# Filler matmuls in the tensor engine's first steps of the attention phase

A Trainium2 kernel in raw Bass, reviewed for correctness before it was run.

## The reference

~~~python
import math
import jax, jax.numpy as jnp
from jax import lax
import numpy as np
D_MODEL = 1024
BATCH = 1
SEQ = 2048
DEPTH = 2
N_MIXERS = 2
N_GLA = (DEPTH + 1) // 2
N_POOL = DEPTH // 2
GLA_HEADS = 4
GLA_KD = D_MODEL // 2
GLA_VD = D_MODEL
GLA_DK = GLA_KD // GLA_HEADS
GLA_DV = GLA_VD // GLA_HEADS
GLA_GATE_RANK = 16
GLA_GATE_NORMALIZER = 16.0
GLA_CHUNK = 64
GLA_IN = 2 * GLA_KD + 2 * GLA_VD + GLA_GATE_RANK
POOL_EXPAND = 2
POOL_WIDTH = POOL_EXPAND * D_MODEL
POOL_WINDOWS = (2, 4, 8, 16)
POOL_GROUPS = len(POOL_WINDOWS)
POOL_GW = POOL_WIDTH // POOL_GROUPS
DEEPNORM_ALPHA = (2.0 * DEPTH) ** 0.25
DEEPNORM_BETA = (8.0 * DEPTH) ** -0.25
LN_EPS = 1e-5
RMS_EPS = 1e-6
kernel_name = "gla_pool_interleaved_deepnorm"
def _layernorm(x, g, b):
    xf = x.astype(jnp.float32)
    mu = jnp.mean(xf, axis=-1, keepdims=True)
    var = jnp.mean(jnp.square(xf - mu), axis=-1, keepdims=True)
    y = (xf - mu) * lax.rsqrt(var + LN_EPS) * g.astype(jnp.float32) + b.astype(jnp.float32)
    return y.astype(x.dtype)
def _gla_mixer(x, w_in, w_gk, b_gk, norm_w, w_out):
    B, T, _ = x.shape
    nc = T // GLA_CHUNK
    h = (x @ w_in).astype(jnp.float32)
    q, k, v, g, lr = jnp.split(
        h, [GLA_KD, 2 * GLA_KD, 2 * GLA_KD + GLA_VD, 2 * GLA_KD + 2 * GLA_VD], axis=-1)
    gk = jax.nn.log_sigmoid(lr @ w_gk.astype(jnp.float32) + b_gk.astype(jnp.float32))
    gk = gk / GLA_GATE_NORMALIZER
    def heads(t, dh):
        return t.reshape(B, nc, GLA_CHUNK, GLA_HEADS, dh).transpose(0, 3, 1, 2, 4)
    q = heads(q, GLA_DK) * (GLA_DK ** -0.5)
    k = heads(k, GLA_DK)
    v = heads(v, GLA_DV)
    gk = heads(gk, GLA_DK)
    bcum = jnp.cumsum(gk, axis=-2)
    b_last = bcum[..., -1:, :]
    qe = q * jnp.exp(bcum)
    ke = k * jnp.exp(-bcum)
    kd = k * jnp.exp(b_last - bcum)
    mask = jnp.tril(jnp.ones((GLA_CHUNK, GLA_CHUNK), dtype=bool))
    scores = jnp.einsum('bhncd,bhnsd->bhncs', qe, ke)
    scores = jnp.where(mask, scores, 0.0)
    o_intra = jnp.einsum('bhncs,bhnsv->bhncv', scores, v)
    kv = jnp.einsum('bhncd,bhncv->bhndv', kd, v)
    decay = jnp.exp(b_last[..., 0, :])
    def step(S, inp):
        dec, kvc = inp
        return dec[..., None] * S + kvc, S
    S0 = jnp.zeros((B, GLA_HEADS, GLA_DK, GLA_DV), jnp.float32)
    _, S_prev = lax.scan(step, S0, (jnp.moveaxis(decay, 2, 0), jnp.moveaxis(kv, 2, 0)))
    S_prev = jnp.moveaxis(S_prev, 0, 2)
    o = o_intra + jnp.einsum('bhncd,bhndv->bhncv', qe, S_prev)
    o = o.transpose(0, 2, 3, 1, 4).reshape(B, T, GLA_HEADS, GLA_DV)
    o = o * lax.rsqrt(jnp.mean(jnp.square(o), axis=-1, keepdims=True) + RMS_EPS)
    o = o * norm_w.astype(jnp.float32)
    o = o.reshape(B, T, GLA_VD) * jax.nn.silu(g)
    return o.astype(x.dtype) @ w_out
def _pool_mixer(x, w_in, w_grp, b_grp, scale, w_out):
    B, T, _ = x.shape
    h = x @ w_in
    u, z = jnp.split(h, [POOL_WIDTH], axis=-1)
    u = u.astype(jnp.float32).reshape(B, T, POOL_GROUPS, POOL_GW)
    cs = jnp.cumsum(u, axis=1)
    pos = jnp.arange(1, T + 1, dtype=jnp.float32)
    pooled = []
    for gi, w in enumerate(POOL_WINDOWS):
        cs_g = cs[:, :, gi]
        lag = jnp.pad(cs_g, ((0, 0), (w, 0), (0, 0)))[:, :T]
        cnt = jnp.minimum(pos, float(w))[None, :, None]
        pooled.append((cs_g - lag) / cnt)
    p = jnp.stack(pooled, axis=2) - u
    m = jnp.einsum('btgc,gcd->btgd', p, w_grp.astype(jnp.float32)) + b_grp.astype(jnp.float32)
    m = m.reshape(B, T, POOL_WIDTH) * scale.astype(jnp.float32)
    y = m * jax.nn.silu(z.astype(jnp.float32))
    return y.astype(x.dtype) @ w_out
def setup_inputs(seed: int = 0) -> dict:
    key = jax.random.key(seed)
    ks = jax.random.split(key, 16)
    f32 = jnp.float32
    nrm = lambda k, s, sc: (jax.random.normal(k, s, f32) * sc)
    return {
        "x": jax.random.normal(ks[0], (BATCH, SEQ, D_MODEL), f32),
        "gla_w_in": nrm(ks[1], (N_GLA, D_MODEL, GLA_IN), D_MODEL ** -0.5),
        "gla_w_gk": nrm(ks[2], (N_GLA, GLA_GATE_RANK, GLA_KD), GLA_GATE_RANK ** -0.5),
        "gla_b_gk": nrm(ks[3], (N_GLA, GLA_KD), 0.02),
        "gla_norm_w": 1.0 + nrm(ks[4], (N_GLA, GLA_DV), 0.02),
        "gla_w_out": nrm(ks[5], (N_GLA, GLA_VD, D_MODEL), GLA_VD ** -0.5 * DEEPNORM_BETA),
        "pool_w_in": nrm(ks[6], (N_POOL, D_MODEL, 2 * POOL_WIDTH), D_MODEL ** -0.5),
        "pool_w_grp": nrm(ks[7], (N_POOL, POOL_GROUPS, POOL_GW, POOL_GW), POOL_GW ** -0.5),
        "pool_b_grp": nrm(ks[8], (N_POOL, POOL_GROUPS, POOL_GW), 0.02),
        "pool_scale": 1.0 + nrm(ks[9], (N_POOL, POOL_WIDTH), 0.02),
        "pool_w_out": nrm(ks[10], (N_POOL, POOL_WIDTH, D_MODEL), POOL_WIDTH ** -0.5 * DEEPNORM_BETA),
        "ln_g": 1.0 + nrm(ks[11], (DEPTH, D_MODEL), 0.02),
        "ln_b": nrm(ks[12], (DEPTH, D_MODEL), 0.02),
    }
def reference(x, gla_w_in, gla_w_gk, gla_b_gk, gla_norm_w, gla_w_out,
              pool_w_in, pool_w_grp, pool_b_grp, pool_scale, pool_w_out, ln_g, ln_b):
    for i in range(DEPTH):
        j = i // N_MIXERS
        if i % N_MIXERS == 0:
            y = _gla_mixer(x, gla_w_in[j], gla_w_gk[j], gla_b_gk[j], gla_norm_w[j], gla_w_out[j])
        else:
            y = _pool_mixer(x, pool_w_in[j], pool_w_grp[j], pool_b_grp[j], pool_scale[j], pool_w_out[j])
        x = _layernorm(DEEPNORM_ALPHA * x + y, ln_g[i], ln_b[i])
    return x
_drawn_inputs = setup_inputs
def setup_inputs(seed=0):
    import zlib
    import numpy as np
    out = dict(_drawn_inputs(seed))
    spreads = {}
    factors = {'gla_b_gk': 8.0, 'gla_norm_w': 8.0, 'pool_b_grp': 8.0, 'pool_scale': 8.0}
    for name, (base, spread) in spreads.items():
        noise = np.random.default_rng([zlib.crc32(name.encode()), seed]).standard_normal(out[name].shape)
        drawn = base * np.exp(spread * noise) if base else spread * noise
        out[name] = __import__('jax').numpy.asarray(drawn.astype(out[name].dtype))
    for name, factor in factors.items():
        out[name] = (out[name] * factor).astype(out[name].dtype)
    return out
~~~

## The kernel before

This version passed the check below.

Parts that the change does not touch are left out, as marked.

~~~python
import concourse.bass as bass
from concourse import mybir
from contextlib import ExitStack
F32 = mybir.dt.float32
F32R = mybir.dt.float32r
I32 = mybir.dt.int32
ALU = mybir.AluOpType
ACT = mybir.ActivationFunctionType
ds = bass.ds
P = 128
SEQ = 2048
D = 1024
KT = D // P
HEADS = 4
DK = 128
DV = 256
CHUNK = 64
GATE_RANK = 16
GATE_NORMALIZER = 16.0
NT = SEQ // P
BLK = 512
NB = SEQ // BLK
KD = HEADS * DK
VD = HEADS * DV
POOL_W = 2048
WINDOWS = (2, 4, 8, 16)
GROUPS = len(WINDOWS)
GW = POOL_W // GROUPS
GT = GW // P
MT = POOL_W // P
PAD = max(WINDOWS)
ALPHA = 4.0 ** 0.25
LN_EPS = 1e-5
RMS_EPS = 1e-6
SBUF_START, SBUF_END = 16512, 229344
PRODUCTS = 7
HALF_K = KT // 2
ORDER = (1, 5, 6, 2, 7, 3, 4)
DMA = 16
class Program:
    ROWS = 2
    QKV_LOADS = 5
    def __init__(self, nc, ctx, a):
        self.nc, self.at, self.a = nc, SBUF_START, a
        sems = lambda name, n: [ctx.enter_context(nc.semaphore(f"{name}{i}")) for i in range(n)]
        self.ps = ctx.enter_context(nc.psum_tensor("banks", [P, 8, BLK], F32))
        scratch = lambda name, shape: nc.dram_tensor(name, shape, F32).ap()
# ... lines 48 to 65 left out
        self.mix_at = self.at
        self.mean_w = self.place("mean_w", [P, P], F32R)
        self.mask = self.place("mask", [P, HEADS, P])
        self.keep_at = self.at
# ... lines 70 to 159 left out
def split_product(nc, out, a_hi, a_lo, b_hi, b_lo, first, last):
    nc.tensor.matmul(out, a_hi, b_hi, start=first, stop=False, skip_group_check=True)
    nc.tensor.matmul(out, a_hi, b_lo, start=False, stop=False, skip_group_check=True)
    return nc.tensor.matmul(out, a_lo, b_hi, start=False, stop=last, skip_group_check=True)
def prepare(nc, p, a):
    IN, ROWS = 4, 2
    V_LOADS = {1: (0, 0), 7: (0, BLK), 3: (HALF_K, BLK), 2: (HALF_K, 0)}
    V_LOADS_AT = {6: 1, 8: 7, 11: 3, 14: 2}
    V_PARTS = {1: 4, 7: 8, 5: 12, 3: 12, 6: 16, 2: 16, 4: 16}
    FIRST_PART = 18
    PAIR_AT = 23
    OUT_LAG = 2
# ... lines 172 to 183 left out
    with ExitStack():
        held = []
        def sem(name):
            held.append(nc.alloc_semaphore("p_" + name))
# ... lines 188 to 203 left out
        TILES = GROUPS * KT
        SPLIT_AT = 2
# ... lines 206 to 210 left out
        def constants(dve):
            nc.vector.memset(p.mean_w[:].bitcast(F32), 1.0 / DV)
            nc.vector.memset(p.eps_rms[:], RMS_EPS)
            nc.vector.memset(p.eps_ln[:], LN_EPS)
# ... lines 215 to 221 left out
        with nc.Block() as block:
# ... lines 223 to 281 left out
            def _(pool):
# ... lines 283 to 317 left out
                nc.gpsimd.tensor_tensor(s4[:], a12, s2[:], ALU.subtract)
            @block.tensor
            def _(pe):
                def turn(n):
# ... lines 322 to 324 left out
                    for c in range(GT):
                        last = nc.tensor.transpose(turned_ps[n % 2][:, c * P:(c + 1) * P],
                                                   w_in[n % IN][:, c * P:(c + 1) * P], p.ident[:])
                    last.then_inc(turned, 1)
                def turn_x(t):
# ... lines 330 to 332 left out
                    for k in range(KT):
                        last = nc.tensor.transpose(x_ps[t % 2][:, k, :], rows[t % ROWS][:, k * P:(k + 1) * P],
                                                   p.ident[:])
                    last.then_inc(x_turned, 1)
# ... lines 337 to 412 left out
        for s in held:
            nc.gpsimd.sem_clear(s)
            nc.release_semaphore(s)
def project(nc, p, a):
    V_STEPS = NT // 2
    EPOCH = V_STEPS
    STEPS = 3 * EPOCH
    UNITS = (("g", 0), ("g", 1), ("qk", 0), ("qk", 1), ("g", 2), ("qk", 2), ("qk", 3), ("g", 3))
    STEP_OF = {unit: r for r, unit in enumerate(UNITS)}
    HALF = SEQ // 2
    HALF_CHUNKS = HALF // CHUNK
    POS = {j: n for n, j in enumerate(ORDER)}
    PAIR_ROWS = 2 * GATE_RANK
    RANK_ROWS = 3 * PAIR_ROWS
    GATE_AT = {0: (1, 1), 1: (3, 3), 2: (5, 0), 3: (6, 4)}
    ABS_AT = {0: (1, 1), 1: (3, 3), 2: (5, 0), 3: (6, 4)}
    LN_AT = {0: (1, 2), 1: (3, 4), 2: (5, 1), 3: (6, 5)}
    SUB_AT = {0: (1, 3), 1: (3, 5), 2: (5, 2), 3: (7, -1)}
    SCAN_AT = {0: (1, 5), 1: (4, -1), 2: (5, 4), 3: (7, 0)}
    EXPS_AT = {0: (2, 0), 1: (4, 0), 2: (5, 5), 3: (7, 1)}
    ENDS_AT = {0: (2, 1), 1: (4, 1), 2: (6, -1), 3: (7, 2)}
    ENDS_EXP_AT = {0: (2, 2), 1: (4, 2), 2: (6, 0), 3: (7, 2)}
    Q_AT = {0: (3, -1), 1: (4, 2), 2: (6, -1), 3: (7, 2)}
    KEYS_AT = {0: ((3, -1), (2, 5)), 1: ((4, 3), (4, 4)), 2: ((6, 1), (6, 0)), 3: ((7, 3), (7, 5))}
    TURN_KEYS_AT = {0: (3, 2), 1: (4, 6), 2: (6, 3), 3: (8, 2), 7: (7, 6)}
    COPY_KEYS_AT = {0: (3, 2), 1: (5, -1), 2: (6, 3), 3: (8, 2), 7: (8, -1)}
    GK_PART_AT = {0: (0, 3), 1: (2, 3), 2: (4, 3), 3: (5, 3)}
    SILU_AT = {0: (1, 4), 1: (2, 4), 2: (5, 2), 3: (8, 5)}
    NORM_AT = {0: (2, -1), 1: (3, 1), 2: (6, 2), 3: (9, -1)}
    LATE_P5 = (STEP_OF["qk", 1], STEP_OF["qk", 3])
    LAST = 2 * HEADS - 1
    NATIVE = (5, 6)
    TURN_HI = {0: (0, 3), 1: (0, 4), 2: (0, 5), 3: (1, -1), 4: (1, 0), 5: (1, 3), 6: (1, 5)}
    TURN_LO = {0: (0, 4), 1: (0, 5), 2: (1, -1), 3: (1, 0), 4: (1, 1), 5: (1, 5), 6: (2, 1)}
# ... lines 447 to 489 left out
    def sem(name):
        held.append(nc.alloc_semaphore("h_" + name))
# ... lines 492 to 509 left out
    MAIN, ALT = 0, 1
# ... lines 511 to 558 left out
    CHAINED = 3
    def keys_due(i, n):
        return [(m, o) for o in range(2) for m in due({h: at[o] for h, at in KEYS_AT.items()}, i, n)]
    with nc.Block() as block:
        @block.sync
        def _(sp):
# ... lines 565 to 708 left out
            store_kn(LAST)
        @block.tensor
        def _(pe):
            def free(i, j):
# ... lines 713 to 730 left out
            def product(i, n):
# ... lines 732 to 740 left out
                if n == 0 and i < 2:
                    nc.tensor.matmul(bank(i, 6), w_hi[1][:, 0, :], x_hi[1][:, 0, :], start=True, stop=True)
                free(i, j)
                opens = j in (1, 5)
                for k in range(HALF_K):
                    if native(i, n):
                        last = nc.tensor.matmul(shaped(i, bank(i, j)), w_raw[j][:, k, :], moving(i, x_raw[j], k),
                                                start=opens and k == 0, stop=k == HALF_K - 1, skip_group_check=True)
                        continue
                    last = split_product(nc, shaped(i, bank(i, j)), w_hi[j][:, k, :], w_lo[j][:, k, :],
                                         moving(i, x_hi[j], k), moving(i, x_lo[j], k), opens and k == 0, k == HALF_K - 1)
                last.then_inc(product_mm, 1)
            def rank_rows(i):
# ... lines 754 to 758 left out
                for n, parts in enumerate((((1, 0), (2, HALF_K)), ((1, 0), (5, 0), (3, HALF_K)))):
                    count = 0
                    for j, first in parts:
                        if j in (5, 3):
                            pe.wait_ge(x_lo_done, turns_to(half + 1, POS[j]))
                        for k in range(HALF_K):
                            for x in (x_hi[j], x_lo[j]):
                                count += 1
                                last = nc.tensor.matmul(shaped(i, p.ps[0:RANK_ROWS, 6 + n, :]), rank_w[:, first + k, :],
                                                        moving(i, x, k), start=count == 1,
                                                        stop=count == len(parts) * 2 * HALF_K)
                    last.then_inc(rank_mm, 1)
            def gate_rows(m):
# ... lines 772 to 774 left out
                for n in range(2):
                    nc.tensor.matmul(p.ps[:, 6 + n, :], w_gk[:], rank[:, n * BLK:(n + 1) * BLK], start=True, stop=True
                                     ).then_inc(gk_mm, 1)
            def turn_keys(m):
                for n in range(2):
                    pe.wait_ge(k_done[n], m + 1)
                for n in range(2):
                    for c in range(HALF_K):
                        t = n * HALF_K + c
                        last = nc.tensor.transpose(p.ps[:, 6 + n, c * P:(c + 1) * P], sums[:, t * P:(t + 1) * P], p.ident[:])
                    last.then_inc(turned, 1)
            def turn_x(u):
# ... lines 787 to 789 left out
                for k in range(KT):
                    last = nc.tensor.transpose(p.ps[:, 6 + k // HALF_K, k % HALF_K * P:(k % HALF_K + 1) * P],
                                               rows[:, k * P:(k + 1) * P], p.ident[:])
                last.then_inc(x_turned, 1)
# ... lines 794 to 1207 left out
    for s in held:
        nc.gpsimd.sem_clear(s)
        nc.release_semaphore(s)
def attend_and_norm(nc, p, a, phase):
# ... lines 1212 to 1248 left out
    v_hi0, v_lo0, v_hi1, v_lo1 = (p.place(f"a_v_{n}", [P, VD], F32R) for n in ("hi0", "lo0", "hi1", "lo1"))
    v_hi, v_lo = [v_hi0, v_hi1], [v_lo0, v_lo1]
    p.at = p.out_end
    stage_rows = [p.place("a_stage_rows0", [P, 2, 2 * P])]
# ... lines 1253 to 1256 left out
    sem = lambda name: phase.enter_context(nc.semaphore("a_" + name))
# ... lines 1258 to 1261 left out
    out_stored = p.x1_stored
    (w_hi_done, w_lo_done, zeroed, scored, masked, kv_mm, states, o_mm, squared, summed, rms_mid, rms_done, o_read,
     gated_done, o_hi_done, o_lo_done, y_mm, y_read, stats_done, moments_done, rstd_done, shifted, normed,
     out_done, kv_hi_done, kv_lo_done, sum_hi_done, sum_lo_done) = (
        sem(n) for n in (
            "w_hi_done", "w_lo_done", "zeroed", "scored", "masked", "kv_mm", "states", "o_mm", "squared", "summed",
            "rms_mid", "rms_done", "o_read", "gated_done", "o_hi_done", "o_lo_done", "y_mm", "y_read", "stats_done",
            "moments_done", "rstd_done", "shifted", "normed", "out_done", "kv_hi_done",
            "kv_lo_done", "sum_hi_done", "sum_lo_done"))
    y_early = sem("y_early")
    score_ps = p.ps[:, 0, :]
    o_ps = p.ps[:, 1:3, :].rearrange("p b c -> p (b c)")
    kv_ps = p.ps[:, 3:5, :].rearrange("p b c -> p (b c)")
    sum_ps = p.ps[:, 5, :]
    y_ps = [p.ps[:, 6 + half, :] for half in range(2)]
    LAG, TAIL = 2, 3
    STAGED = NT // 2
    CHUNKS = NT // 2
    def run(engine, step, end):
        for t in range(TAIL + 1):
            step(t, t % 2, min(t, TAIL), t // 2)
        with engine.Fori((TAIL + 1) // 2, STAGED // 2) as pair:
            for s in range(2):
                step(pair * 2 + s, s, TAIL, pair)
        for t in range(STAGED, end):
            step(t, t % 2, TAIL, t // 2, t - STAGED)
    def has(t, lag, behind):
        return lag >= behind and not (isinstance(t, int) and t - behind >= NT)
    def has_next(t):
        return not (isinstance(t, int) and t + 1 >= NT)
    def ends(t):
        return isinstance(t, int) and t >= NT
    def staged(c):
        return c is not None and c < CHUNKS
    def staged_before(c):
        return c is not None and 1 <= c <= CHUNKS
    def sync(sp, load_first, load_second):
        def load_g(t, s):
            sp.dma_start(g[s][:], p.g_tiles[ds(t, 1), :, :].rearrange("o p c -> (o p) c")).then_inc(g_loaded[s], DMA)
        def load_x(t, s):
            sp.dma_start(x[s][:], a["x"][0][ds(t * P, P), :]).then_inc(x_loaded[s], DMA)
        def load_stage_rows(c, pair, kk, r):
            if c:
                sp.wait_ge(st_turned, c * 2 - 1 + r)
            sp.wait_ge(out_stored[kk], (pair - 1) * DMA)
            sp.wait_ge(out_stored[1 - kk], (pair + (kk - 2)) * DMA)
            rows = p.x1[ds((pair + 4 * r - STAGED // 2) * P, P), :].rearrange("p (h c) -> p h c", h=2)
            sp.dma_start(stage_rows[r][:], rows[:, :, kk * 2 * P:(kk + 1) * 2 * P]).then_inc(st_rows[r], DMA)
        for i in range(4):
            first, col = (2 + i % 2) * HALF_K, (HEADS - 1) * 2 + i // 2
            sp.dma_start(p.g_tiles[first:first + HALF_K, :, col * P:(col + 1) * P].rearrange("t p c -> p t c"),
                         p.g_main[:, i, :].rearrange("p (t c) -> p t c", c=P)).then_inc(p.g_stored[0], DMA)
        load_g(0, 0)
        load_g(1, 1)
        load_x(0, 0)
        load_x(1, 1)
        def step(t, s, lag, pair, c=None):
            static = isinstance(t, int)
            if static and t == TAIL:
                for half, n in enumerate((6 * 4, 2 * 4)):
                    sp.wait_ge(p.g_stored[half], n * DMA)
                for tiles_stored, n in ((p.q_stored, 2), (p.k_stored, 4), (p.kn_stored, 2)):
                    sp.wait_ge(tiles_stored, 2 * HEADS * n * DMA)
            if staged(c):
                for r in range(2):
                    load_stage_rows(c, pair, s, r)
            if static and t == NT:
                sp.wait_ge(o_mm, NT)
                sp.wait_ge(kv_mm, NT - 1)
                p.load_pair(sp, p.pair_raw0, GT, 0)
                sp.wait_ge(gated_done, NT - 1)
                load_second(sp)
                sp.wait_ge(st_stored, CHUNKS * PRODUCTS * DMA)
                load_first(sp)
            if lag >= 1 and not (static and t + 1 >= NT):
                sp.wait_ge(gated_done, t)
                load_g(t + 1, 1 - s)
            if has(t, lag, TAIL):
                sp.wait_ge(out_done, (t - TAIL) * 2 + 2)
                sp.dma_start(p.x1[ds((t - TAIL) * P, P), :], out[1 - s][:]).then_inc(out_stored[1 - s], DMA)
            if not (static and t + 2 >= NT):
                sp.wait_ge(o_mm, t + 1)
                p.load_qkv(sp, t + 2, s)
            if lag >= LAG and not (static and t >= NT):
                sp.wait_ge(y_read, (t - LAG) * 2 + 2)
                load_x(t, s)
        def store_last():
            sp.wait_ge(out_done, NT * 2)
            sp.dma_start(p.x1[(NT - 1) * P:NT * P, :], out[1][:]).then_inc(out_stored[1], DMA)
        def y_begun():
            sp.wait_ge(y_early, 1)
        def y_ended():
            sp.wait_ge(y_mm, NT * 2)
        run(sp, step, NT + 2)
        return y_begun, y_ended, store_last
    def tensor(pe):
        def mean(t, c):
            pe.wait_ge(sum_lo_done, t)
            pe.wait_ge(rms_mid, t - 1)
            if staged_before(c):
                pe.wait_ge(st_copied, c * 2)
            nc.tensor.matmul(sum_ps, p.mean_w[:], sum_hi[:], start=True, stop=False)
            nc.tensor.matmul(sum_ps, p.mean_w[:], sum_lo[:], start=False, stop=True).then_inc(summed, 1)
        def y_half(t, s, half, lag, c):
            u = t - LAG
            if half == 0:
                pe.wait_ge(o_lo_done, u + 1)
                pe.wait_ge(w_lo_done, KT)
                pe.wait_ge(y_read, u * 2)
            for kt in range(KT):
                if half == 0 and kt == KT // 4 and has(t, lag, 1):
                    mean(t, c)
                last = split_product(nc, y_ps[half], o_hi[s][:, kt, :], o_lo[s][:, kt, :],
                                     w_hi[:, kt, half * BLK:(half + 1) * BLK],
                                     w_lo[:, kt, half * BLK:(half + 1) * BLK], kt == 0, kt == KT - 1)
            last.then_inc(y_mm, 1)
        def y_last(s):
            pe.wait_ge(o_lo_done, NT)
            for part in range(4):
                for half in range(2):
                    if part == 0:
                        pe.wait_ge(y_read, (NT - 1) * 2 - 1 + half)
                    for kt in range(part * 2, part * 2 + 2):
                        last = split_product(nc, y_ps[half], o_hi[s][:, kt, :], o_lo[s][:, kt, :],
                                             w_hi[:, kt, half * BLK:(half + 1) * BLK],
                                             w_lo[:, kt, half * BLK:(half + 1) * BLK], kt == 0, kt == KT - 1)
                    if part == 3:
                        last.then_inc(y_mm, 1)
                if part == 1:
                    last.then_inc(y_early, 1)
        def turn_stage(t, c, r):
            pe.wait_ge(st_rows[r], (c + 1) * DMA)
            if r:
                pe.wait_ge(st_copied, c * 2 + 1)
            else:
                pe.wait_ge(rms_mid, t)
            for b in range(4):
                last = nc.tensor.transpose(sum_ps[:, b * P:(b + 1) * P], stage_rows[r][:, b // 2, b % 2 * P:(b % 2 + 1) * P],
                                           p.ident[:])
            last.then_inc(st_turned, 1)
        def scores_of(s):
            for h in range(HEADS):
                head = slice(h * P, (h + 1) * P)
                nc.tensor.matmul(score_ps[:, h * P:h * P + CHUNK], k[s][:, head], q[s][:, h, 0:CHUNK],
                                 start=True, stop=True)
                last = nc.tensor.matmul(score_ps[:, h * P + CHUNK:(h + 1) * P], k2[s][:, head],
                                        q[s][:, h, CHUNK:P], start=True, stop=True)
            last.then_inc(scored, 1)
        def kv(s):
            for h in range(HEADS):
                keys, values = slice(h * DK, (h + 1) * DK), slice(h * DV, (h + 1) * DV)
                last = split_product(nc, kv_ps[:, values], kn_hi[s][:, keys], kn_lo[s][:, keys],
                                     v_hi[s][:, values], v_lo[s][:, values], True, True)
            last.then_inc(kv_mm, 1)
        def outputs(s):
            for b in range(2):
                for j in range(4 * b, 4 * b + 4):
                    h = j // 2
                    nc.tensor.matmul(o_ps[:, j * P:(j + 1) * P], v[s][:, j * P:(j + 1) * P],
                                     scores[s][:, h * P:(h + 1) * P], start=j == 4 * b, stop=False,
                                     skip_group_check=True)
                for j in range(4 * b, 4 * b + 4):
                    queries = q[s][:, j // 2, :].rearrange("p (a c) -> p a c", c=CHUNK)[:, 0::2, :]
                    last = nc.tensor.matmul(o_ps[:, j * P:(j + 1) * P].rearrange("p (a c) -> p a c", c=CHUNK),
                                            state[s][:, j * P:(j + 1) * P], queries, start=False, stop=True,
                                            skip_group_check=True)
            last.then_inc(o_mm, 1)
        def step(t, s, lag, pair, c=None):
            attends = has(t, lag, 0)
            if isinstance(t, int) and t == NT + 1:
                y_last(s)
                return
            if attends:
                pe.wait_ge(in_loaded[s], (pair + 1) * (p.QKV_LOADS * DMA))
                pe.wait_ge(masked, t)
                scores_of(s)
                pe.wait_ge(states, t)
                pe.wait_ge(kv_lo_done, t + 1)
                if has_next(t):
                    kv(s)
            if has(t, lag, LAG):
                y_half(t, s, 0, lag, c)
            elif has(t, lag, 1):
                mean(t, c)
            if attends:
                pe.wait_ge(masked, t + 1)
                pe.wait_ge(zeroed, 1)
                pe.wait_ge(o_read, t)
                outputs(s)
            if staged(c):
                turn_stage(t, c, 0)
            if has(t, lag, LAG):
                y_half(t, s, 1, lag, c)
            if staged(c):
                turn_stage(t, c, 1)
        run(pe, step, NT + 2)
        def banks_read():
            pe.wait_ge(masked, NT)
            pe.wait_ge(o_read, NT)
            pe.wait_ge(states, NT - 1)
            pe.wait_ge(rms_mid, NT)
            pe.wait_ge(st_copied, CHUNKS * 2)
        def y_banks_read():
            pe.wait_ge(y_read, NT * 2)
        return banks_read, y_banks_read
    def scalar(act):
        def kv_parts(t, s, pair, lag):
            act.wait_ge(in_loaded[s], (pair + 1) * (p.QKV_LOADS * DMA))
            if lag >= 2:
                act.wait_ge(kv_mm, t - 1)
            nc.scalar.activation(kn_hi[s][:], kn[s][:], ACT.Copy).then_inc(kv_hi_done, 1)
            nc.scalar.activation(v_hi[s][:], v[s][:], ACT.Copy).then_inc(kv_hi_done, 1)
        def w_parts(t, first, end):
            if isinstance(t, int) and t < LAG:
                for kt in range(t * KT // LAG + first, t * KT // LAG + end):
                    act.wait_ge(p.out_loaded[kt // 2], DMA)
                    nc.scalar.activation(w_hi[:, kt, :], raw[:, kt, :], ACT.Copy).then_inc(w_hi_done, 1)
        def norm_scale(t, s, pair):
            u = t - TAIL
            act.wait_ge(shifted, u + 1)
            if isinstance(t, int) and t == TAIL:
                act.wait_ge(p.kn_stored, 2 * HEADS * 2 * DMA)
            act.wait_ge(out_stored[1 - s], (pair + s - 2) * DMA)
            nc.scalar.activation(out[1 - s][:], res[:], ACT.Identity, scale=rstd[:, 0:1], bias=shift[:, 0:1]
                                 ).then_inc(normed, 1)
        def rstd_of(t):
            u = t - LAG
            act.wait_ge(moments_done, u + 1)
            act.wait_ge(normed, u)
            nc.scalar.activation(rstd[:], moments[:, 1:2], ACT.Ln, bias=p.eps_ln[:]).then_inc(rstd_done, 1)
            act.wait_ge(rstd_done, u * 2 + 1)
            nc.scalar.activation(rstd[:], rstd[:], ACT.Exp, scale=-0.5).then_inc(rstd_done, 1)
        def copy_stage(c, r):
            act.wait_ge(st_turned, c * 2 + (r + 1))
            if c:
                act.wait_ge(st_sum, c * 4)
                act.wait_ge(st_stored, c * (PRODUCTS * DMA))
            stage = stage_b if r else stage_a
            nc.scalar.activation(stage[:].rearrange("p h k t -> p (h k t)"), sum_ps, ACT.Copy).then_inc(st_copied, 1)
        kv_parts(0, 0, 0, 0)
        nc.scalar.preload_act_table_set("natural_log_exp_and_others")
        def sum_part(t):
            act.wait_ge(summed_squares, t)
            nc.scalar.activation(sum_hi[:], square_sum[:], ACT.Copy).then_inc(sum_hi_done, 1)
        def step(t, s, lag, pair, c=None):
            if has(t, lag, 1) and not ends(t):
                sum_part(t)
            if staged_before(c):
                copy_stage(c - 1, 1)
            if has(t, lag, TAIL):
                norm_scale(t, s, pair)
            if has(t, lag, 1):
                u = t - 1
                act.wait_ge(summed, t)
                act.wait_ge(o_read, u)
                nc.scalar.activation(rms[:].rearrange("p h c -> p (h c)"), sum_ps, ACT.Ln,
                                     bias=p.eps_rms[:]).then_inc(rms_mid, 1)
                act.wait_ge(rms_mid, t)
                nc.scalar.activation(rms[:], rms[:], ACT.Exp, scale=-0.5).then_inc(rms_done, 1)
                act.wait_ge(gated_done, t)
                if lag >= TAIL:
                    act.wait_ge(y_mm, t * 2 - 4)
                nc.scalar.activation(o_hi[1 - s][:].rearrange("p k c -> p (k c)"), gated[:], ACT.Copy
                                     ).then_inc(o_hi_done, 1)
            w_parts(t, 0, 2)
            if has_next(t):
                kv_parts(t + 1, 1 - s, pair + s, lag + 1)
            if has(t, lag, 0):
                act.wait_ge(o_mm, t + 1)
                nc.scalar.activation(square[:], o_ps, ACT.Square).then_inc(squared, 1)
            w_parts(t, 2, 4)
            if isinstance(t, int) and t == NT - 1:
                sum_part(NT)
            if staged(c):
                copy_stage(c, 0)
            if has(t, lag, LAG) and not (isinstance(t, int) and t > NT):
                rstd_of(t)
        run(act, step, NT + 2)
        def last_rstd():
            rstd_of(NT + 1)
        def last_scale():
            norm_scale(NT + 2, 0, NT // 2 + 1)
        def y_ended():
            act.wait_ge(y_mm, NT * 2)
        def ended():
            act.wait_ge(out_done, NT * 2)
        return y_ended, last_rstd, last_scale, ended
    def gpsimd(pool):
        t1, t2, t3, t4 = (stage_t[:, n, :, :] for n in range(4))
        b11, b21, b12, b22 = stage_a[:, 0, :, :], stage_a[:, 1, :, :], stage_b[:, 0, :, :], stage_b[:, 1, :, :]
        for c in range(CHUNKS):
            pool.wait_ge(st_copied, 2 * c + 2)
            if c:
                pool.wait_ge(st_stored, c * PRODUCTS * DMA)
            nc.gpsimd.tensor_tensor(t1, b12, b11, ALU.subtract).then_inc(st_sum, 1)
            nc.gpsimd.tensor_tensor(t3, b22, b12, ALU.subtract).then_inc(st_sum, 1)
            pool.wait_ge(st_sum, 4 * c + 1)
            nc.gpsimd.tensor_tensor(t2, b22, t1, ALU.subtract).then_inc(st_sum, 1)
            pool.wait_ge(st_sum, 4 * c + 3)
            nc.gpsimd.tensor_tensor(t4, b21, t2, ALU.subtract).then_inc(st_sum, 1)
            pool.wait_ge(st_sum, 4 * c + 4)
            cols, k = slice(c // 2 * P, (c // 2 + 1) * P), c % 2 * 2
            for j, src in ((1, stage_a[:, 0, :, :]), (2, stage_a[:, 1, :, :]), (3, stage_b[:, 1, :, :]),
                           (5, stage_t[:, 0, :, :]), (6, stage_t[:, 1, :, :]), (7, stage_t[:, 2, :, :]),
                           (4, stage_t[:, 3, :, :])):
                pool.dma_start(p.x_terms[0, j - 1, :, k:k + 2, cols], src).then_inc(st_stored, DMA)
    def vector(dve):
        def advance(t, s):
            dve.wait_ge(kv_mm, t + 1)
            dve.wait_ge(states, t)
            dve.wait_ge(o_mm, t)
            for h in range(HEADS):
                cols = slice(h * DV, (h + 1) * DV)
                last = nc.vector.scalar_tensor_tensor(
                    out=state[1 - s][:, cols], in0=state[s][:, cols], scalar=tile_decay[:, h, ds(t, 1)],
                    in1=kv_ps[:, cols], op0=ALU.mult, op1=ALU.add)
            last.then_inc(states, 1)
        def gate(t, s, pair):
            by_head = lambda ap: ap.rearrange("p (h j c) -> p h j c", j=2, c=P)
            dve.wait_ge(rms_done, t)
            dve.wait_ge(o_lo_done, t - 1)
            nc.vector.tensor_tensor(by_head(gated[:]), by_head(o_ps),
                                    rms[:].unsqueeze(2).to_broadcast([P, HEADS, 2, P]), ALU.mult
                                    ).then_inc(o_read, 1)
            dve.wait_ge(o_read, t)
            dve.wait_ge(g_loaded[1 - s], (pair + s) * DMA)
            nc.vector.tensor_tensor(gated[:], gated[:], g[1 - s][:], ALU.mult).then_inc(gated_done, 1)
        def norm_end(t, s, pair):
            u = t - TAIL
            dve.wait_ge(normed, u + 1)
# ... lines 1592 to 1594 left out
        def residual(t, s, pair):
            u = t - LAG
            dve.wait_ge(ln_loaded, 2 * DMA)
            dve.wait_ge(x_loaded[s], pair * DMA)
            dve.wait_ge(normed, u)
            for half in range(2):
                cols = slice(half * BLK, (half + 1) * BLK)
                dve.wait_ge(y_mm, u * 2 + half + 1)
                nc.vector.scalar_tensor_tensor(out=res[:, cols], in0=x[s][:, cols], scalar=ALPHA,
                                               in1=y_ps[half], op0=ALU.mult, op1=ALU.add).then_inc(y_read, 1)
                dve.wait_ge(y_read, u * 2 + half + 1)
                nc.vector.bn_stats(stats[:, half, :], res[:, cols]).then_inc(stats_done, 1)
# ... lines 1607 to 1609 left out
        def kv_parts(t, s):
            if isinstance(t, int) and t == 1:
                dve.wait_ge(p.g_stored[0], 6 * 4 * DMA)
            for i, (raw_rows, hi, lo) in enumerate(((kn, kn_hi, kn_lo), (v, v_hi, v_lo))):
                dve.wait_ge(kv_hi_done, t * 2 + i + 1)
                if i == 0:
# ... lines 1616 to 1619 left out
        def w_parts(t, first, end):
            if isinstance(t, int) and t < LAG:
                for kt in range(t * KT // LAG + first, t * KT // LAG + end):
                    dve.wait_ge(w_hi_done, kt + 1)
                    nc.vector.tensor_tensor(w_lo[:, kt, :], raw[:, kt, :], w_hi[:, kt, :].bitcast(F32),
# ... lines 1625 to 1647 left out
        def step(t, s, lag, pair, c=None):
# ... lines 1649 to 1664 left out
            if has(t, lag, 1):
                dve.wait_ge(o_hi_done, t)
                dve.wait_ge(gated_done, t)
                if isinstance(t, int) and t == 1:
                    dve.wait_ge(p.q_stored, 2 * HEADS * 2 * DMA)
                nc.vector.tensor_tensor(o_lo[1 - s][:].rearrange("p k c -> p (k c)"), gated[:],
# ... lines 1671 to 1678 left out
            w_parts(t, 2, 4)
            if isinstance(t, int) and t == NT - 1:
                square_sums(NT)
            if has(t, lag, LAG) and not ends(t):
                residual(t, s, pair)
        run(dve, step, NT + 2)
# ... lines 1685 to 1690 left out
        return last_residual, last_shift, last_end
    return sync, tensor, scalar, gpsimd, vector
def pool_mix_and_out(nc, p, a, out_dram, phase):
    HALF = SEQ // 2
    HT = HALF // P // 2
    MIX, OUT = 2 * MT, NT
    STEPS = MIX + OUT
    SECOND = MIX + OUT // 2
    LAST_OF_EPOCH = (-1, MT - 1, MIX - 1, SECOND - 1)
    POS = {j: n for n, j in enumerate(ORDER)}
    NATIVE = (4, 5)
    TURNS = tuple(n for n in range(PRODUCTS) if n not in NATIVE) + NATIVE
    HI_TURNED, LO_TURNED = ({0: (0, 0), 1: (0, 1), 2: (0, 4), 3: (1, -1), 6: (1, 3), 4: (1, 4), 5: (1, 5)},
                            {0: (0, 0), 1: (0, 1), 2: (0, 4), 3: (1, -1), 6: (1, 3), 4: (1, 4), 5: (2, 2)})
    PRELOADED = 2
    TERMS = (5, 6, 7, 4)
    CHUNKS, FIRST_CHUNK = 2 * HT, 2
    OUT_CHUNKS, FIRST_OUT_CHUNK = 2 * HALF_K, MT + 2
    TILES = tuple(range(GT, MT)) + (1, 2, 3, 0) + (0,) + tuple(range(KT, KT + GT)) + tuple(range(GT, KT)) + tuple(range(KT + GT, MT)) + (1, 2, 3)
# ... lines 1710 to 1774 left out
    sem = lambda name: phase.enter_context(nc.semaphore("m_" + name))
# ... lines 1776 to 1791 left out
    SETS = set_of(STEPS - 1) + 1
# ... lines 1793 to 1851 left out
    def sync(sp, y_begun, y_ended, store_last):
# ... lines 1853 to 2007 left out
        for i in range(STEPS - 3, STEPS):
            sp.wait_ge(out_stored[res_at(i)], stores_to(i))
    def tensor(pe, banks_read, y_banks_read):
        def turn_stage(c):
            t, kk = c // 2, c % 2
# ... lines 2013 to 2017 left out
            for s in range(2):
                for half in range(2):
                    for k in range(2):
                        first = (half * HALF_K + 2 * kk + k) * P
                        last = nc.tensor.transpose(p.ps[:, 6 + s, (half * 2 + k) * P:(half * 2 + k + 1) * P],
                                                   rows[s][:, first:first + P], p.ident[:])
            last.then_inc(stage_turned, 1)
# ... lines 2025 to 2047 left out
        def product(i, n):
            j = ORDER[n]
            operands(i, n)
            if n == 0 and i < 2:
                nc.tensor.matmul(bank(i, 6), w_hi[1][:, 0, :], x_hi[1][:, 0, :], start=True, stop=True)
            free(i, j)
            opens = j in (1, 5)
            for k in range(HALF_K):
                if native(i, n):
                    last = nc.tensor.matmul(bank(i, j), weights(set_of(i), j)[:, k, :], x_raw[j][:, k, :],
                                            start=opens and k == 0, stop=k == HALF_K - 1, skip_group_check=True)
                else:
                    last = split_product(nc, bank(i, j), w_hi[j][:, k, :], w_lo[j][:, k, :], x_hi[j][:, k, :],
# ... lines 2061 to 2242 left out
    def vector(dve, last_residual, last_shift, last_end):
# ... lines 2244 to 2360 left out
        for i in range(STEPS):
            o, mixes, follow = i - 1, i < MIX, 0 <= i - 1 < MIX
            if o >= MIX:
                add(o, 4, 1, N1, True)
            if o >= 0:
                next_lo(o, 6)
# ... lines 2367 to 2384 left out
            if not mixes:
                add(i, 5, 1, N2, True)
            next_lo(i, 1)
            for turn in turning(LO_TURNED, i, 1):
# ... lines 2389 to 2392 left out
            if not mixes:
                add(i, 6, 0, N2, True)
            if not late:
                next_lo(i, 2)
# ... lines 2397 to 2403 left out
            if not mixes:
                add(i, 2, 0, N1, True)
            if not late:
                next_lo(i, 3)
# ... lines 2408 to 2438 left out
        norm_moments(STEPS - 1, 0)
        add(STEPS - 1, 4, 1, N1, True)
        norm_end(STEPS - 1, 0)
        norm_moments(STEPS - 1, 1)
        norm_end(STEPS - 1, 1)
    return load_first, load_second, sync, tensor, scalar, gpsimd, vector
def gla_pool_trunk(nc, a, out_dram):
    with ExitStack() as ctx:
# ... lines 2447 to 2449 left out
        with ExitStack() as phase:
            attend = attend_and_norm(nc, p, a, phase)
            load_first, load_second, *mix = pool_mix_and_out(nc, p, a, out_dram, phase)
            with nc.Block() as block:
                @block.sync
                def _(sp):
                    mix[0](sp, *attend[0](sp, load_first, load_second))
                @block.tensor
                def _(pe):
                    mix[1](pe, *attend[1](pe))
# ... lines 2460 to 2469 left out
_INS = ["x", "gla_w_in", "gla_w_gk", "gla_b_gk", "gla_norm_w", "gla_w_out", "pool_w_in", "pool_w_grp",
        "pool_b_grp", "pool_scale", "pool_w_out", "ln_g", "ln_b"]
def kernel(**inputs):
# ... lines 2473 to 2477 left out
    for name in _INS:
        arrays[f"in_{name}"] = np.ascontiguousarray(inputs[name])
        a[name] = nc.dram_tensor(f"in_{name}", arrays[f"in_{name}"].shape, F32, kind="ExternalInput").ap()
    out = nc.dram_tensor("out", (1, SEQ, D), F32, kind="ExternalOutput").ap()
# ... lines 2482 to 2485 left out
~~~

## The change

The tensor engine idles between its bursts in the first two steps of the attention phase, before any output projection exists to fill the gaps, so its clock gate drops back to half rate. The change adds `keep_on`, which issues matmuls whose products nobody reads into the two y banks, from operands already resident in SBUF (`p.mean_w` and the first half of `v_hi[0]`). They are placed around `mean` in step 1 and after `outputs` in steps 0 and 1. The first real y product opens its banks with `start=True`, so the filler results are overwritten.

~~~diff
--- before.py
+++ after.py
@@ -1398,8 +1398,11 @@
             for b in range(4):
                 last = nc.tensor.transpose(sum_ps[:, b * P:(b + 1) * P], stage_rows[r][:, b // 2, b % 2 * P:(b % 2 + 1) * P],
                                            p.ident[:])
             last.then_inc(st_turned, 1)
+        def keep_on(passes):
+            for n in range(passes):
+                nc.tensor.matmul(y_ps[n % 2], p.mean_w[:], v_hi[0][:, 0:BLK], start=True, stop=True)
         def scores_of(s):
             for h in range(HEADS):
                 head = slice(h * P, (h + 1) * P)
                 nc.tensor.matmul(score_ps[:, h * P:h * P + CHUNK], k[s][:, head], q[s][:, h, 0:CHUNK],
@@ -1441,14 +1444,18 @@
                     kv(s)
             if has(t, lag, LAG):
                 y_half(t, s, 0, lag, c)
             elif has(t, lag, 1):
+                keep_on(8)
                 mean(t, c)
+                keep_on(12)
             if attends:
                 pe.wait_ge(masked, t + 1)
                 pe.wait_ge(zeroed, 1)
                 pe.wait_ge(o_read, t)
                 outputs(s)
+            if isinstance(t, int) and t < LAG:
+                keep_on(8)
             if staged(c):
                 turn_stage(t, c, 0)
             if has(t, lag, LAG):
                 y_half(t, s, 1, lag, c)
~~~

## The check

The check is the build for the chip, then a run in the instruction-level simulator with its race detector on. The run must end, and the outputs must be finite and agree with the reference within bounds. The ways it can end:

A. it passes
B. a data race: two accesses to the same memory (SBUF, PSUM or DRAM) that nothing orders, a PSUM bank conflict among them
C. a semaphore race: a wait that different increments can meet, or an increment or clear that is not ordered with a wait and can change what the wait sees
D. deadlock or hang: instructions wait on each other for ever, whether the build finds the cycle, the simulator stops, or the run times out
E. NaN or inf turns up in an output or on the way
F. wrong values: finite, but they differ from the reference by more than the check allows
G. a read of memory that was never written or still holds another tile's data, or an access out of bounds
H. the build refuses the kernel: no space, an operand or instruction that the hardware rules do not allow, or a check of the builder such as low-precision accumulation
I. the chip stops the program with an error

## The review, before the run

**Where the new calls run.** `run` passes `lag = t` for t = 0..3. The `elif has(t, lag, 1)` branch is reached only at t = 1, because from t = 2 `has(t, lag, LAG)` holds and t = NT + 1 returns early. The tail call is limited to t = 0 and 1. The PE order is:
- Step 0: `scores_of(0)`, `kv(0)`, `outputs(0)`, 8 passes.
- Step 1: `scores_of(1)`, `kv(1)`, 8 passes, `mean(1)`, 12 passes, `outputs(1)`, 8 passes.

**PSUM banks 6 and 7 (safe).** In this phase the y banks are first used by `y_half` at t = 2, on the same engine, and `kt == 0` sets `start`. DVE reads them in `residual` only after `y_mm`, which the filler never increments. The earlier uses of these banks in `project` belong to a block that has closed.

**Shapes, dtypes, initialisation (safe).** `p.mean_w` is [128,128] F32R and `v_hi[0][:, 0:BLK]` is [128,512] F32R. The output is one full fp32 bank. `mean_w` is set in `prepare`. The first read of `v_hi[0]` follows `pe.wait_ge(kv_lo_done, t + 1)` at t = 0, the wait that already covers `kv(0)`.

**Semaphores (safe).** The filler has no wait and no increment, so every count is unchanged and no deadlock is added.

**`v_hi[0]` (least trusted).** It is one of two alternating slots: `v_hi = [v_hi0, v_hi1]`. ACT refills slot 0 with tile 2's values during its step 1, through `kv_parts(t + 1, 1 - s, pair + s, lag + 1)`, which is `kv_parts(2, 0, 1, 2)`. That write waits for:
- `in_loaded[0]` at two tiles of loads. SP issues the second set after `sp.wait_ge(o_mm, t + 1)` at t = 0, so after `outputs(0)`.
- `act.wait_ge(kv_mm, t - 1)`, which is `kv_mm >= 1`, so after `kv(0)`.

The `kv_mm` wait was enough while `kv(0)` was the slot's last PE reader. The filler now reads the slot after that increment, so each group needs another edge:
- Step 0's 8 passes and step 1's first 8 passes precede `mean(1)` on PE. Earlier in its step 1 ACT waits `act.wait_ge(summed, t)`, so these are ordered by accident.
- The 12 passes after `mean(1)` come after the `summed` increment. ACT then does Ln and Exp, waits `gated_done >= 1`, copies `o_hi`, runs `w_parts` and reaches `kv_parts`. `gated_done` comes from DVE's `gate(1)`, which needs `rms_done`, `o_lo_done`, `g_loaded` and the old output bank. None of these is a PE event after `mean(1)`.
- The last 8 passes follow `outputs(1)`. `gate(1)` cannot depend on `outputs(1)`, because PE waits `o_read >= 1` from that same gate before it. ACT waits `o_mm >= 2` only after `kv_parts(2)`, and that increment precedes these passes anyway.

The reverse direction gives no order either. Before the last passes PE waits `masked >= 2`, `zeroed >= 1` and `o_read >= 1`. None of them implies that ACT has finished tile 2's `v_hi`. PE's first wait that does is `kv_lo_done >= 3` in step 2, which is later.

So PE reads `v_hi[0][:, 0:512]` while ACT may write `v_hi[0][:]`, with no semaphore between them. The Trainium skill's architecture overview says engines run in parallel and are ordered only by semaphores. Output values would survive, because the products are discarded, but a race detector judges accesses and not whether the result is used. A constant operand, or a `kv_parts(2)` that waited on a filler increment, would be safe.

**Numerics.** No live value changes. Whichever tile the filler reads, the data is finite.

Chances: A 7%, B 87%, C 1%, D 1%, E 0.5%, F 1%, G 1%, H 1%, I 0.5%.

Forecast: B

## The result

The version failed with a data race.

~~~text
RaceCondition: Single-core race (core 0)
WRITE(a_v_hi0_7144) without proper synchronization with prior op READ(a_v_hi0_7144) which is PE instruction #2872, but this WRITE is only synchronized with PE instructions through #2860.
Prior Instruction I-8245 :  PE Matmult out=[dt.float32@banks_set+3584:[[4096, 128], [1, 512]]] in=[dt.float32r@a_v_hi0_7144_set:[[1024, 128], [1, 512]], dt.float32r@mean_w_57_set:[[128, 128], [1, 128]]] start_tensor_calc=True stop_tensor_calc=True tile_size=(128, 128) tile_position=(0, 0) 
Current Instruction I-14486 : ACT Activation out=[dt.float32r@a_v_hi0_7144_set:[[1024, 128], [1, 1024]]] in=[dt.float32@v0_91_set:[[1024, 128], [1, 1024]], 0, 1, 0] func=ActivationFunctionType.Copy  update:S[a_kv_hi_done]++1
~~~

## The repair

A later version passed the same check. Against the failing version:

~~~diff
--- before.py
+++ after.py
@@ -1394,20 +1394,21 @@
             if r:
                 pe.wait_ge(st_copied, c * 2 + 1)
             else:
                 pe.wait_ge(rms_mid, t)
             for b in range(4):
                 last = nc.tensor.transpose(sum_ps[:, b * P:(b + 1) * P], stage_rows[r][:, b // 2, b % 2 * P:(b % 2 + 1) * P],
                                            p.ident[:])
             last.then_inc(st_turned, 1)
         def keep_on(passes):
+            pe.wait_ge(w_hi_done, 1)
             for n in range(passes):
-                nc.tensor.matmul(y_ps[n % 2], p.mean_w[:], v_hi[0][:, 0:BLK], start=True, stop=True)
+                nc.tensor.matmul(y_ps[n % 2], p.mean_w[:], w_hi[:, 0, 0:BLK], start=True, stop=True)
         def scores_of(s):
             for h in range(HEADS):
                 head = slice(h * P, (h + 1) * P)
                 nc.tensor.matmul(score_ps[:, h * P:h * P + CHUNK], k[s][:, head], q[s][:, h, 0:CHUNK],
                                  start=True, stop=True)
                 last = nc.tensor.matmul(score_ps[:, h * P + CHUNK:(h + 1) * P], k2[s][:, head],
                                         q[s][:, h, CHUNK:P], start=True, stop=True)
             last.then_inc(scored, 1)
         def kv(s):
~~~

## Why

The fault is the moving operand of `keep_on`: `nc.tensor.matmul(y_ps[n % 2], p.mean_w[:], v_hi[0][:, 0:BLK], start=True, stop=True)`. `v_hi[0]` is one of two alternating slots, and ACT refills it for tile 2 during its own step 1. The filler matmuls raise no semaphore.

The refill is `kv_parts(t + 1, 1 - s, pair + s, lag + 1)` at t = 1, that is `kv_parts(2, 0, 1, 2)`. It waits `act.wait_ge(kv_mm, t - 1)`, which is `kv_mm >= 1`. Before the change that was enough, because `kv(0)` was the last PE reader of the slot's tile 0 values. The change adds later readers and leaves the wait where it was.

The last PE event known to ACT before that write is `summed`:
- In step 1 ACT waits `act.wait_ge(summed, t)`.
- It then does Ln and Exp, waits `gated_done`, copies `o_hi`, runs `w_parts` and enters `kv_parts`.
- `summed` is raised by the second matmul of `mean`.
- On PE, `keep_on(12)` follows that matmul directly, with no wait between.

The tool's numbers fit this. ACT is synchronized through PE #2860, and the prior read is #2872, twelve later. With #2860 as the last matmul of `mean(1)`, the filler runs from #2861 to #2872, and #2872 is pass n = 11. That pass writes `y_ps[1]`, bank 7, and 7 × 512 = 3584 is the printed offset `banks_set+3584`.

The other groups do not fit. The first two groups lie before the `summed` increment, so ACT is ordered behind them. In the group after `outputs(1)`, an odd pass lies 30 to 36 matmuls after `mean`. Twelve back from there is a matmul of `outputs` that raises nothing ACT has waited on.

The write is the second activation of `kv_parts`: it goes from `v0` to `a_v_hi0` and updates `kv_hi_done`. `kv_parts(4)` waits `kv_mm >= 3`, and `kv(2)` follows every filler pass, so tile 2's refill is the one that races.

The last eight passes are unordered by the same reading of the code. The message names only one pair, so it does not show whether they would have been reported too.

The repair changes the operand to `w_hi[:, 0, 0:BLK]`. In the code shown, ACT writes each `w_hi[:, kt, :]` once in this phase, in `w_parts` for t < LAG. The kt = 0 slice is its first increment of `w_hi_done`. PE itself reads `w_hi` in every later `y_half`, so existing orders for reusing that memory must already come after the filler. This removes the conflict and does not merely hide it.

The added line `pe.wait_ge(w_hi_done, 1)` is the other half. In the code shown PE otherwise first waits on `w_lo_done` in `y_half`, at t = 2, so the filler of step 0 would have had no direct wait on the first write of `w_hi`. It adds no cycle: ACT calls `w_parts(t, 0, 2)` in step 0 before it waits `o_mm >= 1`, and that needs only `p.out_loaded`.

The repair leaves the `keep_on` call sites, the pass counts, the y banks and `p.mean_w` as they were. Keeping `v_hi[0]` and making `kv_parts(2)` wait for an increment on the last filler pass would also order the pair, but it would delay a live refill behind discarded work, and it would first need a check for a deadlock through DVE's step, part of which is left out here (not run).

## On a chip

Probably no wrong output. PE could read a mix of tile 0 and tile 2 values, and the first `split_product` of each `y_half` overwrites that half's bank, as `first_mm` does in the Trainium skill's PSUM page; its SBUF page gives PE and ACT separate SBUF ports, so the read should not disturb ACT's write. This rests on the code and those two pages; no chip run is shown.

## The review in hindsight

The review was right in the class of failure and in the place. The deciding step was to ask, for each filler group separately, which PE event ACT had waited for before `kv_parts(2, 0, 1, 2)`. It set `kv_mm >= 1` against readers that now came after that increment. It then found that `summed` covers the groups before `mean(1)` and not "The 12 passes after `mean(1)`". The tool's gap from #2860 to #2872 is that group.

It also checked the other direction: whether PE had waited for ACT's refill before reading. It found `kv_lo_done >= 3` in step 2, which is too late. It kept the harmlessness of the discarded products apart from the question of order, so the safe values did not lead it to forecast a pass. Its closing suggestion of a constant operand is the direction the repair took.

## What to carry to other kernels

When a change adds a reader to a rotating buffer, find the wait that guards the buffer's next refill and check that the new read comes before the increment that wait counts. A wait placed for the old last reader does not cover a later one. Do this for each call site: here a `summed` wait covered the groups before `mean` and missed the group right after it. A result that is thrown away still makes an access that the race detector checks, so prefer for filler work an operand that is written once, wait for that write, and check that whatever reuses its memory is ordered after the filler.
